# A change to a kernel

A Trainium2 kernel in Tile. Each change is traced through the code before it is run; then its result is given, and at the end why.

## The inputs

From the reference program:

~~~python
D_MODEL = 1024
BATCH = 1
SEQ = 512
DEPTH = 2
HG_HEADS = 4
HG_DIM = 64
HG_WIDTH = HG_HEADS * HG_DIM
HG_CHUNK = 64
ATT_HEADS = 4
ATT_DIM = 64
ATT_WIDTH = ATT_HEADS * ATT_DIM
IDX_HEADS = 8
IDX_DIM = 64
TOPK_MAX = 256
Q_BLOCK = 128
ROPE_THETA = 10000.0
SSM_HEADS = 8
SSM_HEADDIM = 64
SSM_WIDTH = SSM_HEADS * SSM_HEADDIM
SSM_GROUPS = 2
SSM_STATE = 128
SSM_CONV = 4
SSM_CHUNK = 128
CONV_CH = SSM_WIDTH + 2 * SSM_GROUPS * SSM_STATE
MIX_WIDTH = HG_WIDTH + ATT_WIDTH + SSM_WIDTH
IN_SPLITS = (HG_WIDTH, HG_WIDTH, HG_WIDTH, HG_WIDTH,
             ATT_WIDTH, ATT_DIM, ATT_DIM, IDX_HEADS * IDX_DIM, IDX_DIM, IDX_HEADS,
             SSM_WIDTH, CONV_CH, SSM_HEADS)
IN_WIDTH = (4 * HG_WIDTH + ATT_WIDTH + 2 * ATT_DIM + IDX_HEADS * IDX_DIM + IDX_DIM + IDX_HEADS
            + SSM_WIDTH + CONV_CH + SSM_HEADS)
D_FF = 2816
EPS = 1e-6
NEG_BIG = -1e30
kernel_name = "hybrid_hgrn2_dsa_ssd_macaron_adaln"
_drawn_inputs = setup_inputs
def setup_inputs(seed: int = 0) -> dict:
    key = jax.random.key(seed)
    ks = jax.random.split(key, 24)
    f32 = jnp.float32
    def nrm(k, shape, s):
        return jax.random.normal(k, shape, f32) * s
    x = nrm(ks[0], (BATCH, SEQ, D_MODEL), 1.0)
    c = nrm(ks[1], (BATCH, D_MODEL), 1.0)
    w_ada = nrm(ks[2], (DEPTH, D_MODEL, 9 * D_MODEL), 0.5 * D_MODEL ** -0.5)
    b_ada = nrm(ks[3], (DEPTH, 9 * D_MODEL), 0.02)
    norm_g = 1.0 + nrm(ks[4], (DEPTH, 3, D_MODEL), 0.05)
    w_ffn_gu = nrm(ks[5], (DEPTH, 2, D_MODEL, 2 * D_FF), D_MODEL ** -0.5)
    w_ffn_down = nrm(ks[6], (DEPTH, 2, D_FF, D_MODEL), D_FF ** -0.5)
    w_in = nrm(ks[7], (DEPTH, D_MODEL, IN_WIDTH), D_MODEL ** -0.5)
    w_out = nrm(ks[8], (DEPTH, MIX_WIDTH, D_MODEL), MIX_WIDTH ** -0.5)
    lb_logits = nrm(ks[9], (DEPTH, HG_WIDTH), 1.0)
    hg_norm_g = 1.0 + nrm(ks[10], (DEPTH, HG_WIDTH), 0.05)
    idx_k_norm_g = 1.0 + nrm(ks[11], (DEPTH, IDX_DIM), 0.05)
    idx_k_norm_b = nrm(ks[12], (DEPTH, IDX_DIM), 0.01)
    conv_w = nrm(ks[13], (DEPTH, SSM_CONV, CONV_CH), SSM_CONV ** -0.5)
    conv_b = nrm(ks[14], (DEPTH, CONV_CH), 0.01)
    dt0 = jnp.exp(jax.random.uniform(ks[15], (DEPTH, SSM_HEADS), f32, math.log(1e-3), math.log(1e-1)))
    dt_bias = dt0 + jnp.log(-jnp.expm1(-dt0))
    a_log = jnp.log(jax.random.uniform(ks[16], (DEPTH, SSM_HEADS), f32, 1.0, 16.0))
    d_skip = 1.0 + nrm(ks[17], (DEPTH, SSM_HEADS), 0.1)
    ssm_norm_g = 1.0 + nrm(ks[18], (DEPTH, SSM_WIDTH), 0.05)
    final_norm_g = 1.0 + nrm(ks[19], (D_MODEL,), 0.05)
    return {"x": x, "c": c, "w_ada": w_ada, "b_ada": b_ada, "norm_g": norm_g,
            "w_ffn_gu": w_ffn_gu, "w_ffn_down": w_ffn_down, "w_in": w_in, "w_out": w_out,
            "lb_logits": lb_logits, "hg_norm_g": hg_norm_g, "idx_k_norm_g": idx_k_norm_g,
            "idx_k_norm_b": idx_k_norm_b, "conv_w": conv_w, "conv_b": conv_b, "dt_bias": dt_bias,
            "a_log": a_log, "d_skip": d_skip, "ssm_norm_g": ssm_norm_g, "final_norm_g": final_norm_g}
def setup_inputs(seed=0):
    import zlib
    import numpy as np
    out = dict(_drawn_inputs(seed))
    spreads = {}
    factors = {'hg_norm_g': 7.421,
     'idx_k_norm_g': 8.0,
     'idx_k_norm_b': 8.0,
     'conv_b': 8.0,
     'd_skip': 3.173,
     'ssm_norm_g': 3.647}
    for name, (base, spread) in spreads.items():
        noise = np.random.default_rng([zlib.crc32(name.encode()), seed]).standard_normal(out[name].shape)
        drawn = base * np.exp(spread * noise) if base else spread * noise
        out[name] = __import__('jax').numpy.asarray(drawn.astype(out[name].dtype))
    for name, factor in factors.items():
        out[name] = (out[name] * factor).astype(out[name].dtype)
    return out
~~~

## The kernel

This version passes the check below. Parts that the changes do not touch are left out, as marked.

~~~python
import math
from contextlib import ExitStack
import numpy as np
import concourse.bacc as bacc
import concourse.bass as bass
import concourse.tile as tile
from concourse import mybir
from concourse.bass_utils import run_bass_kernel_spmd
F32 = mybir.dt.float32
F32R = mybir.dt.float32r
U8 = mybir.dt.uint8
AF = mybir.ActivationFunctionType
OP = mybir.AluOpType
AX = mybir.AxisListType
P = 128
D = 1024
S = 512
NF = D // P
NB = S // P
DEPTH = 2
DFF = 2816
NJ = DFF // P
EPS = 1e-6
NEG = -1e30
GONE = -3e38
TOPK = 128
IH = 8
# ... lines 28 to 37 stand in the diff
IDXLAT = 5.0
HP = 500
ORD = 'thas'
DORD = 'hiqvcCG'
HOLD = 2.5
RES = 4
EXLAT = 2.5
PTLAT = 4.5
STLAT = 10.0
DTAT = 'st'
IDXV = (1,)
LVE = 'VV'
LDG = 0
MTLAT = 12.0
KDLAT = 5.0
FP = (2,)
KT = (7, 10)
KO = (2, 3, 4, 5, 6, 7)
SLOTS = {"H": 16, "A": 14, "B": 9, "C": 18}
WBUF = 3
GF = (10, 11, 12)
NU = 18
DSPLIT = ((0, 6), (6, 11))
LEVELS = (64, 32, 16, 8, 4, 2, 1)
C_UP, C_LOW, C_NEG, C_COSF, C_SINF, C_COST, C_SINT, C_END = 0, 128, 256, 384, 896, 1408, 1536, 1664
V_BADA, V_NG, V_HGG, V_SSG, V_CW, V_CB, V_DS, V_END = 0, 72, 96, 98, 102, 134, 142, 146
R_KG, R_KB, R_DTB, R_ALOG, R_END = 0, 64, 128, 136, 144
def body(nc, tc, A):
    ctx = ExitStack()
    with ctx:
        pool = lambda name, bufs, **kw: ctx.enter_context(tc.tile_pool(name=name, bufs=bufs, **kw))
        cp = pool("consts", 1)
        wp = pool("weights", 4)
        ap = pool("acts", 1)
        sp = pool("small", 2)
        pm = pool("psmm", 2, space=bass.MemoryType.PSUM)
        pq = pool("pssm", 2, space=bass.MemoryType.PSUM)
        V, ACT, PE, GP = nc.vector, nc.scalar, nc.tensor, nc.gpsimd
        def act(tag, name, dt=F32, shape=(P, S)):
            return ap.tile(list(shape), dt, name=name, tag="act" + tag, bufs=SLOTS[tag])
        def mm(name, shape=(P, S)):
            return pm.tile(list(shape), F32, name=name, tag="mm")
        def sm(name, shape=(P, S)):
            return pq.tile(list(shape), F32, name=name, tag="sm", bufs=6)
        def pair(name):
            return [sm(name) for _ in range(2)]
        def blk(b):
            return slice(b * P, (b + 1) * P)
        with tc.high_priority(0):
            ident = cp.tile([P, P], F32, name="ident")
            nc.sync.dma_start(ident, A["ident"])
            cT = cp.tile([P, NF], F32, name="cT")
            nc.sync.dma_start(cT, A["cT"])
            vec = [cp.tile([P, V_END], F32, name=f"vec{l}") for l in range(DEPTH)]
# ... lines 92 to 100 stand in the diff
        negm = cst[:, C_NEG:C_NEG + P]
        cosF = cst[:, C_COSF:C_COSF + S]
        sinF = cst[:, C_SINF:C_SINF + S]
        cosT = cst[:, C_COST:C_COST + P].rearrange("p (b i) -> p b i", b=NB)
        sinT = cst[:, C_SINT:C_SINT + P].rearrange("p (b i) -> p b i", b=NB)
        fng = cp.tile([P, NF], F32, name="fng")
        masks = cp.tile([P, len(LEVELS), NB * 64], U8, name="masks")
        lbl = cp.tile([P, DEPTH, 2], F32, name="lbl")
        rows = [cp.tile([P, R_END], F32, name=f"rows{l}") for l in range(DEPTH)]
        def late_constants():
            nc.sync.dma_start(cst, A["cst"])
            nc.sync.dma_start(vec[1], A["vecs"][1])
            nc.sync.dma_start(fng, A["fng"])
            nc.sync.dma_start(lbl, A["lbl"])
            for l in range(DEPTH):
                nc.sync.dma_start(rows[l], A["rows"][l])
        ones = cp.tile([P, P], F32, name="ones")
        V.memset(ones, 1.0)
        mhalf = cp.tile([P, 16], F32, name="mhalf")
        V.memset(mhalf, -0.5)
        cond = cp.tile([P, NF], F32, name="cond")
        with tc.high_priority(0):
            ACT.activation(cond, cT, AF.Silu)
            crow = cp.tile([P, 2, S], F32, name="crow")
            for h in range(2):
                ps = mm("crowp")
                for k in range(4):
                    PE.transpose(ps[:, blk(k)], cond[:, 4 * h + k:4 * h + k + 1].to_broadcast([P, P]), ident)
                ACT.activation(crow[:, h], ps, AF.Copy)
        hst = [[cp.tile([P, P], F32, name=f"hst{i}{f}") for f in range(2)] for i in range(2)]
        for t in hst[0] + hst[1]:
            GP.memset(t, 0.0)
        lbs = cp.tile([P, DEPTH, 2, 2], F32, name="lbs")
# ... lines 134 to 140 stand in the diff
            V.tensor_add(t0, e0, e1)
            V.reciprocal(t0, t0)
            V.tensor_mul(e0, e0, t0)
            V.tensor_mul(e1, e1, t0)
            V.tensor_sub(lbs[:, 0, 0], e0, e0)
            V.tensor_add(t0, e0, e1)
            V.tensor_sub(lbs[:, 1, 0], t0, e0)
            for l in range(DEPTH):
                V.tensor_scalar(lbs[:, l, 1], lbs[:, l, 0], -1.0, 1.0, op0=OP.mult, op1=OP.add)
        mod = [cp.tile([P, NU, 4], F32, name=f"mod{l}") for l in range(DEPTH)]
# ... lines 151 to 189 stand in the diff
        ssq_t = {}
        def sumsq(f, h=slice(0, S), tag="C", eng=GP):
            sq = act(tag, "sq")
            ACT.activation(sq[:, h], X[f][:, h], AF.Square)
            if f == 0:
                ssq_t["t"] = sq
            else:
                (eng if f < NF - 1 else V).tensor_add(ssq_t["t"][:, h], ssq_t["t"][:, h], sq[:, h])
        def update(f, ps, gate, nxt, done, h=slice(0, S)):
            V.scalar_tensor_tensor(X[f][:, h], ps[:, h], gate, X[f][:, h], op0=OP.mult, op1=OP.add)
            if done:
                sumsq(f, h)
            if nxt:
                xsplit(*nxt, f)
        def scaled_x(f, h):
            ACT.activation(X[f][:, h], X[f][:, h], AF.Copy, scale=fng[:, f:f + 1])
        def finish(h, prb):
            rb = act("C", "rb", shape=(P, HS))
            ACT.activation(rb, prb, AF.Copy)
            for f in range(0, NF, 2):
                t = act("C", "fin", shape=(P, 2, HS))
                V.tensor_mul(t[:, 0], X[f][:, h], prb)
                if f in FP:
                    GP.tensor_mul(t[:, 1], X[f + 1][:, h], rb)
                else:
                    V.tensor_mul(t[:, 1], X[f + 1][:, h], prb)
                (nc.sync, nc.scalar)[f // 2 % 2].dma_start(A["out"][:, f:f + 2, h], t)
        def rstd(bs, tag):
            n = len(bs)
            ps = tag("msps", (P, n))
            for i, b in enumerate(bs):
                PE.matmul(ps[:, i:i + 1], ssq_t["t"][:, blk(b)], ones[:, 0:1], start=True, stop=True)
            rs = sp.tile([P, n], F32, name="rs")
            ssq_t["mean"] = V.tensor_scalar(rs, ps, 1.0 / D, EPS, op0=OP.mult, op1=OP.add).ins
            GP.tensor_tensor(rs, rs, mhalf[:, :n], op=OP.pow)
            return rs
        def spread_rows(rs, tag):
            n = rs.shape[-1]
            rb = tag("rsb", (P, n * P))
            for i in range(n):
                PE.transpose(rb[:, blk(i)], rs[:, i:i + 1].to_broadcast([P, P]), ident)
            return rb
        def first_tiles():
            hh = [act("H", "hhi", F32R) for f in range(NF)]
            hl = [act("H", "hlo", F32R) for f in range(NF)]
            return hh, hl
        ahead = []
        def xsplit(l, i, f):
            hi, lo = act("H", "xhi", F32R), act("H", "xlo", F32R)
            g = gsc[l][:, i, f:f + 1]
            ACT.activation(hi, X[f], AF.Copy, scale=g)
            V.scalar_tensor_tensor(lo, X[f], g, hi.bitcast(F32), op0=OP.mult, op1=OP.subtract)
            ahead.append((hi, lo))
        def lead(l, i, ws, ps):
            ts = []
            if LDG:
                with tc.high_priority(WAHEAD):
                    for wh, wl, raw in ws:
                        r4 = raw.rearrange("p (a b m) -> p a b m", a=4, b=2)
                        GP.tensor_tensor(r4, r4,
                                         mod[l][:, i * 6:i * 6 + 4, 1::2][:, :, :, None].to_broadcast([P, 4, 2, P]),
                                         op=OP.mult)
                        r = act("A", "shw", shape=(P, P))
                        V.tensor_reduce(r, raw.rearrange("p (q m) -> p m q", q=NF), axis=AX.X, op=OP.add)
                        ts.append(r)
            else:
                with tc.high_priority(WAHEAD):
                    for wh, wl, raw in ws:
                        t = act("A", "shw", shape=(P, P))
                        V.tensor_scalar(t, raw[:, blk(0)], shift_of(l, i, 0), None, op0=OP.mult)
                        for q in range(1, NF):
                            V.scalar_tensor_tensor(t, raw[:, blk(q)], shift_of(l, i, q), t, op0=OP.mult, op1=OP.add)
                        ts.append(t)
            pb = sm("pb", (P, 2))
            with tc.manual_schedule(engines={mybir.EngineType.PE}):
                for k, (xh, xl) in enumerate(ahead):
                    if k == KR[0]:
                        rs = rstd(range(NB), sm)
                    if k == KR[1]:
                        rb = act("C", "rb")
                        ACT.activation(rb, spread_rows(rs, sm), AF.Copy)
                    for (wh, wl, _), p in zip(ws, ps):
                        mm3(p, wh[:, blk(k)], wl[:, blk(k)], xh, xl, k == 0, k == NF - 1)
            for c, t in enumerate(ts):
                PE.matmul(pb[:, c:c + 1], t, ones[:, 0:1], start=True, stop=True)
            ahead.clear()
            sb = sp.tile([P, 2], F32, name="sb")
            V.tensor_copy(sb, pb)
            hh, hl, tt = [], [], []
            with tc.manual_schedule(engines={mybir.EngineType.DVE}):
                for f in range(NF + 1):
                    if f < NF:
                        hi, t = act("H", "hhi", F32R), act("C", "ht")
                        V.scalar_tensor_tensor(t, X[f], gsc[l][:, i, f:f + 1], rb, op0=OP.mult, op1=OP.mult)
                        ACT.activation(hi, t, AF.Identity, bias=shift_of(l, i, f))
                        hh.append(hi)
                        tt.append(t)
                    if f:
                        lo = act("H", "hlo", F32R)
                        V.scalar_tensor_tensor(lo, tt[f - 1], shift_of(l, i, f - 1), hh[f - 1].bitcast(F32),
                                               op0=OP.add, op1=OP.subtract)
                        hl.append(lo)
            return hh, hl, sb, rb
        def weights(src, n, keep=False, eng=None):
            with tc.high_priority(max(0, min(WAHEAD, tc.cur_priority - floor[0]))):
                raw = wp.tile([P, n], F32, name="wraw", tag="wraw")
                nc.sync.dma_start(raw, src)
                hi = wp.tile([P, n], F32R, name="whi", tag="whi", bufs=WBUF)
                lo = wp.tile([P, n], F32R, name="wlo", tag="wlo", bufs=WBUF)
                ACT.activation(hi, raw, AF.Copy)
                (eng or V).tensor_sub(lo, raw, hi.bitcast(F32))
            return (hi, lo, raw) if keep else (hi, lo)
        clk = [0.0]
        def tick(us):
            clk[0] += us
        def weave(dense, chains):
            when = lambda e: e[0]() if callable(e[0]) else e[0]
            src, todo = [0.0, dense], [[0.0, g] for g in chains]
            while src or todo:
                live = todo + ([src] if src else [])
                e = next((e for e in live if when(e) <= clk[0]), None)
                if e is None:
                    e = min(live, key=when)
                    assert when(e) < math.inf
                    clk[0] = when(e)
                r = next(e[1], e)
                if r is not e:
                    e[0] = r if callable(r) else clk[0] + (r or 0.0)
                elif e is src:
                    src = None
                else:
                    todo.remove(e)
        def mm3(ps, wh, wl, xh, xl, first, last):
            tick(0.681)
            PE.matmul(ps, wh, xh, start=first, stop=False)
            PE.matmul(ps, wh, xl, start=False, stop=False)
# ... lines 326 to 398 stand in the diff
                        pg, pu = mm("pg"), sm("pu")
                        with tc.issue_after(floor[1]):
                            wg, wu = [weights(A["wgu"][l, w, j, g], 1024) for g in range(2)]
                        for (wh, wl), ps in ((wg, pg), (wu, pu)):
# ... lines 403 to 414 stand in the diff
                    hi = act("A", "ahi", F32R)
                    if jj % 2 == 0:
                        lo2 = act("B", "alo", F32R, (P, 2, S))
# ... lines 418 to 426 stand in the diff
                for f in range(NF):
                    pd = mm("pd")
                    ws = [weights(A["wdn"][l, w, hf, f, :, j0 * P:j1 * P], (j1 - j0) * P) for j0, j1 in DSPLIT]
                    def down(h, j0, j1):
                        for j in range(j0, j1):
                            g = j >= DSPLIT[1][0]
                            wh, wl = ws[g]
                            c = blk(j - DSPLIT[g][0])
                            mm3(pd[:, h], wh[:, c], wl[:, c], ah[j][:, h], al[j][:, h], j == 0, j == n - 1)
                    gate = gate_of(l, i, f)
                    if hf == 0 or nxt or f < NF - 1:
                        down(slice(0, S), 0, n)
                        update(f, pd, gate, nxt if hf else None, hf)
                        if hf and nxt is None:
                            scaled_x(f, slice(0, S))
                    else:
                        with tc.manual_schedule(engines={mybir.EngineType.PE}):
                            down(half(0), 0, n)
                            update(f, pd, gate, None, hf, half(0))
                            scaled_x(f, half(0))
                            pd = mm("pd")
                            down(half(1), 0, KT[0])
                            rs = rstd((0, 1), sm)
                            down(half(1), KT[0], KT[1])
                            prb = spread_rows(rs, sm)
                            down(half(1), KT[1], n)
                            update(f, pd, gate, None, hf, half(1))
                            rs = rstd((2, 3), sm)
                            scaled_x(f, half(1))
                            with tc.issue_after(ssq_t["mean"]):
                                finish(half(0), prb)
                            finish(half(1), spread_rows(rs, sm))
                    next(side, None)
# ... lines 460 to 463 left out
        def mixer(l, nxt):
            iqp = pair("pq")
            hh, hl, sb, rb = lead(l, 1, [weights(A["winF"][l, 2 + c], 1024, True) for c in range(2)], iqp)
            with tc.manual_schedule(engines={mybir.EngineType.PE}):
                mixer_woven(l, nxt, iqp, hh, hl, sb, rb)
        def mixer_woven(l, nxt, iqp, hh, hl, sb, rb):
            vc, rw = vec[l], rows[l]
            at = {}
# ... lines 472 to 474 left out
            def mark(k, lat):
                at[k] = clk[0] + lat
            def need(*ks):
                return lambda: max(at.get(k, math.inf) for k in ks)
# ... lines 479 to 482 left out
            def fm(c):
                wh, wl = weights(A["winF"][l, c], 1024, eng=GP if c in GF else None)
                ps = mm("pf")
                for k in range(NF):
                    mm3(ps, wh[:, blk(k)], wl[:, blk(k)], hh[k], hl[k], k == 0, k == NF - 1)
                    yield
                return ps
            def tm_group(name, n, kc, evac):
                ws = [weights(A[name][l, q], kc * n) for q in range(NF // kc)]
                for bp in range(2):
                    pp = mm("pt", (P, 2, n))
                    for kk in range(NF):
                        wh, wl = ws[kk // kc]
                        k = kk % kc
                        wk = slice(k * n, (k + 1) * n)
                        for u in range(2):
                            b = 2 * bp + u
                            o = pp[:, u]
                            first = kk == 0 and u == 0
                            last = kk == NF - 1 and u == 1
                            g = dict(skip_group_check=True)
                            PE.matmul(o, hh[kk][:, blk(b)], wh[:, wk], start=first, stop=False, **g)
                            PE.matmul(o, hl[kk][:, blk(b)], wh[:, wk], start=False, stop=False, **g)
                            PE.matmul(o, hh[kk][:, blk(b)], wl[:, wk], start=False, stop=last, **g)
# ... lines 507 to 509 left out
            def rope_fm(ps, c=None, tag="A"):
                raw = act(tag, "rraw")
                if c is None:
                    ACT.activation(raw, ps, AF.Copy)
                else:
                    tc.keep_in_program_order(V.tensor_mul(raw, ps, rb))
                    ACT.activation(raw, raw, AF.Identity, bias=sb[:, c:c + 1])
                o = act(tag, "rope")
                for q in range(4):
                    d = q ^ 1
                    nc.scalar.dma_start(o[32 * q:32 * q + 32], raw[32 * d:32 * d + 32])
                V.tensor_tensor(o, o, sinF, op=OP.mult)
                GP.tensor_tensor(raw, raw, cosF, op=OP.mult)
                V.tensor_add(o, o, raw)
                return o
            kv = sp.tile([P, NB, 208], F32, name="kv", bufs=1)
            ak, av, ik, iw, dtr = (kv[:, :, c0:c1] for c0, c1 in ((0, 64), (64, 128), (128, 192), (192, 200), (200, 208)))
            iqr, aqr, kr_ = [], [], []
            def keys():
                V.tensor_scalar(iw, iw, IH ** -0.5 * 64 ** -0.5, None, op0=OP.mult)
                mean = sp.tile([P, NB], F32, name="lnm")
                V.tensor_reduce(mean, ik, axis=AX.X, op=OP.add)
                V.tensor_scalar(mean, mean, 1.0 / 64, None, op0=OP.mult)
                V.tensor_tensor(ik, ik, bc(mean, NB, 64), op=OP.subtract)
                lsq = act("A", "lsq", shape=(P, NB, 64))
                ACT.activation(lsq, ik, AF.Square)
                var = sp.tile([P, NB], F32, name="lnv")
                V.tensor_reduce(var, lsq, axis=AX.X, op=OP.add)
                V.tensor_scalar(var, var, 1.0 / 64, EPS, op0=OP.mult, op1=OP.add)
                GP.tensor_tensor(var, var, mhalf[:, :NB], op=OP.pow)
                V.tensor_tensor(ik, ik, bc(var, NB, 64), op=OP.mult)
                V.tensor_tensor(ik, ik, rw[:, None, R_KG:R_KG + 64].to_broadcast([P, NB, 64]), op=OP.mult)
                V.tensor_tensor(ik, ik, rw[:, None, R_KB:R_KB + 64].to_broadcast([P, NB, 64]), op=OP.add)
                t1 = sp.tile([P, NB, 32], F32, name="rt1")
                for src in (ik, ak):
                    kr = act("A", "kr", shape=(P, NB, 2, 64))
                    x1, x2 = src[:, :, 0:32], src[:, :, 32:64]
                    o1, o2 = kr[:, :, 0, 0:32], kr[:, :, 0, 32:64]
                    V.tensor_tensor(t1, x2, sinT, op=OP.mult)
                    V.tensor_tensor(o1, x1, cosT, op=OP.mult)
                    V.tensor_tensor(o1, o1, t1, op=OP.subtract)
                    V.tensor_tensor(t1, x1, sinT, op=OP.mult)
                    V.tensor_tensor(o2, x2, cosT, op=OP.mult)
                    V.tensor_tensor(o2, o2, t1, op=OP.add)
                    ACT.activation(kr[:, :, 1], kr[:, :, 0], AF.Copy)
                    kr_.append(kr)
# ... lines 556 to 560 left out
            def d_forget():
                kf.append(act("B", "kf", shape=(P, 2, S)))
                lf.append(act("B", "lf", shape=(P, 2, S)))
                for f in range(2):
# ... lines 565 to 567 left out
                    ACT.activation(k_, ps, AF.Sigmoid, scale=-1.0)
                    ub = lbs[:, l, 1, f:f + 1]
                    V.tensor_scalar(l_, l_, ub, lbs[:, l, 0, f:f + 1], op0=OP.mult, op1=OP.add)
# ... lines 571 to 600 left out
            def d_conv():
                for f in range(NF):
                    ps = yield from fm(10 + f)
                    raw, t = act("C", "xraw"), act("C", "xbc")
# ... lines 605 to 637 left out
            def topk():
# ... lines 639 to 652 left out
                last = [0.0]
# ... lines 654 to 683 left out
            def select():
                for j in range(1, NB):
# ... lines 686 to 689 left out
                    for r in range(TOPK // 8):
                        first = V.max(m8, acc[:, :n])
# ... lines 692 to 709 left out
            def hgrn():
# ... lines 711 to 743 left out
                ready = clk[0] + 6.0
                for li, m in enumerate(LEVELS):
                    xl = cur
# ... lines 747 to 762 left out
                    ready = nready
# ... lines 764 to 786 left out
                last = clk[0] + KDLAT
                for b in range(NB):
                    yield need_pair(last)
                    last = clk[0] + STLAT
# ... lines 791 to 825 left out
                    sq = sp.tile([P, 4, 64], F32, name="hsq")
# ... lines 827 to 834 left out
            def attends():
# ... lines 836 to 838 left out
                for j in range(NB):
# ... lines 840 to 842 left out
                    bias = negm if j == 0 else selb[j][:, :n]
# ... lines 844 to 899 left out
            def ssd():
# ... lines 901 to 942 left out
                def decays(b):
# ... lines 944 to 974 left out
                    for g in range(2):
                        mt = mts[:, g]
                        for r in range(4):
# ... lines 978 to 981 left out
                            else:
                                ACT.activation(mt[:, r], pr[g][:, blk(r)], AF.Relu, scale=-1.0,
                                               bias=acs[:, b, h:h + 1])
# ... lines 985 to 987 left out
                def outputs(b, prev, xdt, bt, mts, ready):
# ... lines 989 to 1018 left out
                    for g in range(2):
                        sq = sp.tile([P, 256], F32, name="ssq", bufs=1)
# ... lines 1021 to 1053 left out
            def ysplit(f0, tag):
# ... lines 1055 to 1060 left out
                for f in (f0, f0 + 1):
                    ps = pp[f - f0]
                    if tag == "B":
                        t = act("B", "yhl", F32R, (P, 2, S))
                        hi, lo = t[:, 0], t[:, 1]
                    else:
                        hi, lo = act(tag, "yhi", F32R), act(tag, "ylo", F32R)
# ... lines 1068 to 1076 left out
            def halves(name):
# ... lines 1078 to 1083 left out
            def project(ks, tile, load, nxt, last):
                for f in range(NF):
                    if not last and f == RES:
                        yield need("tail")
                    wh, wl, off = load(f)
# ... lines 1089 to 1115 left out
        spread = lambda us: [v for u in us for v in (0, u)]
# ... lines 1117 to 1152 left out
def lay_out(x, c, w_ada, b_ada, norm_g, w_ffn_gu, w_ffn_down, w_in, w_out, lb_logits, hg_norm_g,
            idx_k_norm_g, idx_k_norm_b, conv_w, conv_b, dt_bias, a_log, d_skip, ssm_norm_g, final_norm_g):
    C = np.ascontiguousarray
    fm = lambda v: v.reshape(-1, P).T
    I = {}
# ... lines 1158 to 1167 left out
    vecs, rows = [], []
# ... lines 1169 to 1182 left out
    hq, hf, hi, hg, aq, ak, av, iq, ik, iw, sz, sxbc, sdt = np.split(
# ... lines 1184 to 1202 left out
def build(I):
    nc = bacc.Bacc("TRN2", target_bir_lowering=False, num_devices=1,
                   dynamic_dma_scratch_size=2048)
    A = {k: nc.dram_tensor(k, v.shape, mybir.dt.from_np(v.dtype), kind="ExternalInput").ap() for k, v in I.items()}
    A["out"] = nc.dram_tensor("out", (P, NF, S), F32, kind="ExternalOutput").ap()
# ... lines 1208 to 1213 left out
    I = lay_out(**{k: np.asarray(v) for k, v in inputs.items()})
# ... lines 1215 to 1218 left out
~~~

## The check

Each version is built for the chip and then run in the instruction-level simulator with its race detector on. The run must end, and the outputs must be finite and agree with the reference within bounds. A version can fail by a data race, a semaphore race, a deadlock, NaN or inf, wrong values, a read of memory that it has not written, or a refusal by the build. The simulator fills memory that was never written with NaN and refuses most reads of bytes that still belong to an earlier tile. Tile gives a tile its slot at its first write; tiles of one tag take their slots in the order in which the code first writes them, while other ready work may be reordered; a deadlock over slots is found when the kernel is built.

## Change 1, to the kernel above

~~~diff
--- before.py
+++ after.py
@@ -28,10 +28,16 @@
 AH = 4
 SH = 8
 WAHEAD = 3000
-SEQ = "xwxwxwxxxxx"
-WE = (1, 0, 0, 1)
+EV = "s0 x0 w0 w1 s1 x1 w2 s2 x2 w3 s3 x3 w4 s4 x4 x5 s5 x6 x7 s6 s7 h0 w5 h1 w6 h2 w7 h3 h4 h5 h6 h7"
+BYTES = {"s": 0.52, "h": 0.52, "x": 0.26, "w": 0.52}
+RATE = 0.39
+DMA0 = 4.6
 KR = (4, 5)
 NA = 8
+AW = "BwwBwwB"
+RT = (2.0, 4.0)
+SQL = 1.5
+MANUAL = ("PE", "DVE", "Activation", "SP")
 SPACE = 1.6
 LEVLAT = 6.0
 ATTLAT = 6.5
@@ -92,9 +98,7 @@
             nc.sync.dma_start(vec[0], A["vecs"][0])
             X = []
             for f in range(NF):
-                t = cp.tile([P, S], F32, name=f"x{f}")
-                nc.sync.dma_start(t, A["xT"][:, f, :])
-                X.append(t)
+                X.append(cp.tile([P, S], F32, name=f"x{f}"))
         cst = cp.tile([P, C_END], F32, name="cst")
         upm = cst[:, C_UP:C_UP + P]
         lowm = cst[:, C_LOW:C_LOW + P]
@@ -134,7 +138,7 @@
         def lower_bounds():
             w = cp.tile([P, 4, 2], F32, name="lbw")
             e0, e1, t0 = w[:, 0], w[:, 1], w[:, 2]
-            V.tensor_tensor(t0, lbl[:, 0], lbl[:, 1], op=OP.max)
+            tc.keep_in_program_order(V.tensor_tensor(t0, lbl[:, 0], lbl[:, 1], op=OP.max))
             V.tensor_tensor(e0, lbl[:, 0], t0, op=OP.subtract)
             V.tensor_tensor(e1, lbl[:, 1], t0, op=OP.subtract)
             ACT.activation(w[:, 0:2], w[:, 0:2], AF.Exp)
@@ -151,39 +155,29 @@
         gsc = [cp.tile([P, 3, NF], F32, name=f"gsc{l}") for l in range(DEPTH)]
         gate_of = lambda l, i, f: mod[l][:, i * 6 + 4 + f // 4, f % 4:f % 4 + 1]
         shift_of = lambda l, i, f: mod[l][:, i * 6 + f // 2, 2 * (f % 2) + 1:2 * (f % 2) + 2]
-        def ada(l, u, first=False):
+        def ada(l, u):
             part = sp.tile([P, 4, 2], F32, name="adap", bufs=3)
             for q in range(8):
                 c, h = divmod(q, 2)
                 raw = act("C", "adaw")
-                dma = nc.sync.dma_start(raw, A["wada"][l, u, q]).ins
-                if first:
-                    floor[1] = dma
+                nc.sync.dma_start(raw, A["wada"][l, u, q])
                 V.scalar_tensor_tensor(raw, raw, 1.0, crow[:, h], op0=OP.mult, op1=OP.mult,
                                        accum_out=part[:, c, h:h + 1])
-                if first and q % 4 == 3:
-                    ada_fin(l, u, part, (c - 1, c + 1))
-                    yield
-            if not first:
-                ada_fin(l, u, part, (0, 4))
-        def ada_fin(l, u, part, cs):
-            c0, c1 = cs
-            m = mod[l][:, u, c0:c1]
-            V.tensor_add(m, part[:, c0:c1, 0], part[:, c0:c1, 1])
-            V.tensor_add(m, m, vec[l][:, V_BADA + 4 * u + c0:V_BADA + 4 * u + c1])
+            m = mod[l][:, u, :]
+            V.tensor_add(m, part[:, :, 0], part[:, :, 1])
+            V.tensor_add(m, m, vec[l][:, V_BADA + 4 * u:V_BADA + 4 * u + 4])
             i, r = divmod(u, 6)
             if r < 4:
-                f0, f1 = 2 * r + c0 // 2, 2 * r + c1 // 2
+                f0, f1 = 2 * r, 2 * r + 2
                 o = V_NG + i * NF
-                V.scalar_tensor_tensor(gsc[l][:, i, f0:f1], mod[l][:, u, c0:c1:2], 1.0,
+                V.scalar_tensor_tensor(gsc[l][:, i, f0:f1], mod[l][:, u, 0:4:2], 1.0,
                                        vec[l][:, o + f0:o + f1], op0=OP.add, op1=OP.mult)
             elif i != 1:
                 V.tensor_scalar(m, m, 0.5, None, op0=OP.mult)
         def ada_side(items):
             for it in items:
                 if it:
-                    for _ in ada(*it):
-                        pass
+                    ada(*it)
                 yield
         HS = S // 2
         half = lambda th: slice(th * HS, (th + 1) * HS)
@@ -326,73 +320,228 @@
             PE.matmul(ps, wl, xh, start=False, stop=last)
         floor = [0, None]
         def begin(pre):
-            with tc.high_priority(0):
-                for f in range(NF):
-                    sumsq(f, tag="A", eng=V)
-                rs = rstd(range(NB), mm)
-                rb = act("A", "rb")
-                ACT.activation(rb, spread_rows(rs, mm), AF.Copy)
-                hh, hl = first_tiles()
-                W = {}
-                def product(k, j):
+            first = {}
+            with tc.high_priority(0), tc.manual_schedule(engines=set(getattr(mybir.EngineType, e) for e in MANUAL)):
+                part = cp.tile([P, NF, 2], F32, name="part0")
+                b1 = cp.tile([P, 4, 2], F32, name="bada1")
+                V.tensor_scalar(b1, vec[0][:, V_BADA:V_BADA + 16].rearrange("p (u c) -> p u c", u=4)[:, :, 0::2],
+                                1.0, None, op0=OP.add)
+                tiles = [(0, 0), (0, 1), (1, 0), (1, 1), (2, 0), (2, 1), (3, 0), (3, 1)]
+                NL = 5
+                bank = [sm("pgu") for _ in range(6)]
+                bank += [None, None]
+                ss = mm("ssq")
+                W, XK, HK, raws, here, g_ok = {}, {}, {}, {}, set(), set()
+                av, todo, pend, cnt = {}, [], [], [0] * 8
+                t = dict(dve=5.0, dma=DMA0, pe=7.0)
+                nada = [0]
+                def dve(us, at=0.0):
+                    t["dve"] = max(t["dve"], at) + us
+                    return t["dve"]
+                def flush(keep=()):
+                    for f in pend[:]:
+                        pend.remove(f)
+                        f()
+                def product(n, k):
+                    if bank[n] is None:
+                        bank[n] = mm("pgu")
+                    wh, wl = W[n]
+                    xh, xl = (XK if n < NL else HK)[k]
                     b = blk(k % 4)
-                    for (wh, wl), ps in zip(W[j], pre[j]):
-                        mm3(ps, wh[k // 4][:, b], wl[k // 4][:, b], hh[k], hl[k], k == 0, k == NF - 1)
-                units = [ada(0, u, True) for u in range(4)]
-                k = 0
-                for step in SEQ:
-                    if step == "x":
-                        next(units[k // 2], None)
-                        t = act("A", "ht")
-                        GP.tensor_mul(t, X[k], rb)
-                        g = dict(scale=gsc[0][:, 0, k:k + 1], bias=shift_of(0, 0, k))
-                        ACT.activation(hh[k], t, AF.Identity, **g)
-                        ACT.activation(t, t, AF.Identity, **g)
-                        V.tensor_sub(hl[k], t, hh[k].bitcast(F32))
-                        for j in W:
-                            product(k, j)
-                        k += 1
+                    mm3(bank[n], wh[k // 4][:, b], wl[k // 4][:, b], xh, xl, cnt[n] == 0, cnt[n] == NF - 1)
+                    cnt[n] += 1
+                def pump(until):
+                    while todo and t["pe"] < until:
+                        c = [e for e in todo if e[0] <= until]
+                        if not c:
+                            break
+                        e = min(c, key=lambda e: e[1:3])
+                        todo.remove(e)
+                        t["pe"] = max(t["pe"], e[0]) + e[3]
+                        e[4]()
+                def ready(n, k):
+                    if n in W and k in (XK if n < NL else HK):
+                        at = max(av[("w", n)], av[("x" if n < NL else "h", k)]) + 0.15
+                        todo.append((at, 2 if n < NL else 1, (k, n), 0.681, lambda: product(n, k)))
+                def got_w(n):
+                    for k in range(NF):
+                        ready(n, k)
+                def got_x(k):
+                    for n in range(NL):
+                        ready(n, k)
+                def got_h(k):
+                    for n in range(NL, 8):
+                        ready(n, k)
+                def square(k):
+                    sq = act("A", "sq")
+                    ACT.activation(sq, X[k], AF.Square)
+                    def go():
+                        PE.matmul(ss, ones, sq, start=k == 0, stop=k == NF - 1)
+                        if k == NF - 1:
+                            root()
+                    todo.append((t["dma"] + SQL, 0, (k, 0), 0.87, go))
+                rbv = []
+                def root():
+                    rows_ = act("A", "rows")
+                    ACT.activation(rows_, ss, AF.Copy)
+                    def turn():
+                        ms = mm("msps")
+                        for b in range(NB):
+                            PE.transpose(ms[:, blk(b)], rows_[:, blk(b)], ident)
+                        rs = sp.tile([P, NB], F32, name="rs")
+                        V.tensor_scalar(rs, ms[:, 0::P], 1.0 / D, EPS, op0=OP.mult, op1=OP.add)
+                        GP.tensor_tensor(rs, rs, mhalf[:, :NB], op=OP.pow)
+                        def spread():
+                            rb = act("C", "rb")
+                            ACT.activation(rb, spread_rows(rs, mm), AF.Copy)
+                            rbv.append(rb)
+                        todo.append((t["pe"] + RT[1], 0, (9, 0), 0.44, spread))
+                    todo.append((t["pe"] + RT[0], 0, (8, 0), 0.44, turn))
+                def split_x(k):
+                    tag = "H" if k < 6 else "C"
+                    hi, lo = act(tag, "xhi", F32R), act(tag, "xlo", F32R)
+                    g = gsc[0][:, 0, k:k + 1]
+                    ACT.activation(hi, X[k], AF.Copy, scale=g)
+                    def low():
+                        V.scalar_tensor_tensor(lo, X[k], g, hi.bitcast(F32), op0=OP.mult, op1=OP.subtract)
+                        av[("x", k)] = dve(0.745)
+                        XK[k] = (hi, lo)
+                        got_x(k)
+                    pend.append(low)
+                def ada_chunk(k, h):
+                    n = nada[0]
+                    nada[0] += 1
+                    if AW[n % len(AW)] == "w":
+                        raw = wp.tile([P, 1024], F32, name="adaw", tag="wraw")
                     else:
-                        j = len(W)
-                        if j < 2:
-                            pre[j] = mm("pg"), sm("pu")
-                        else:
-                            t = pair("pgu")
-                            pre[j] = tuple(t)
-                        W[j] = [first_weights(A["wgu"][0, 0, j, g], WE[j], j > 1) for g in range(2)]
-                        for q in range(k):
-                            product(q, j)
+                        raw = act("B", "adaw", F32, (P, 2, S)).rearrange("p q s -> p (q s)")
+                    c = 2 * (k % 2) + h
+                    floor[1] = nc.sync.dma_start(raw.rearrange("p (q s) -> p q s", q=2),
+                                                 A["wada"][0, k // 2, 2 * c:2 * c + 2].rearrange("q p s -> p q s")).ins
+                    V.scalar_tensor_tensor(raw, raw, 1.0, crow.rearrange("p q s -> p (q s)"), op0=OP.mult, op1=OP.mult,
+                                           accum_out=part[:, k, h:h + 1])
+                    dve(1.22, t["dma"])
+                def weight(n):
+                    j, g = tiles[n]
+                    src = A["wgu"][0, 0, j, g]
+                    if n < NL:
+                        raw = [act("C", "fraw") for _ in range(2)]
+                        for q in range(2):
+                            nc.sync.dma_start(raw[q], src[:, q * S:(q + 1) * S])
+                        raws[n] = raw
+                    else:
+                        r = wp.tile([P, 1024], F32, name="wraw", tag="wraw")
+                        nc.sync.dma_start(r, src)
+                        raw = [r[:, :S], r[:, S:]]
+                    if n <= NL:
+                        hi = [act("A", "fw", F32R) for _ in range(2)]
+                        l2 = act("B", "fw", F32R, (P, 2, S))
+                        lo = [l2[:, 0], l2[:, 1]]
+                    else:
+                        a = wp.tile([P, 1024], F32R, name="whi", tag="whi", bufs=WBUF)
+                        b = wp.tile([P, 1024], F32R, name="wlo", tag="wlo", bufs=WBUF)
+                        hi, lo = [[v[:, :S], v[:, S:]] for v in (a, b)]
+                    for q in range(2):
+                        ACT.activation(hi[q], raw[q], AF.Copy)
+                    def low():
+                        for q in range(2):
+                            V.tensor_sub(lo[q], raw[q], hi[q].bitcast(F32))
+                        W[n] = (hi, lo)
+                        av[("w", n)] = dve(1.4)
+                        got_w(n)
+                    pend.append(low)
+                def shift_x(n):
+                    ht = act("C", "ht")
+                    V.scalar_tensor_tensor(ht, X[n], gsc[0][:, 0, n:n + 1], rbv[0], op0=OP.mult, op1=OP.mult)
+                    dve(0.745)
+                    flush()
+                    hi, lo = act("H", "hhi", F32R), act("H", "hlo", F32R)
+                    ACT.activation(hi, ht, AF.Identity, bias=shift_of(0, 0, n))
+                    hh.append(hi)
+                    hl.append(lo)
+                    def low():
+                        V.scalar_tensor_tensor(lo, ht, shift_of(0, 0, n), hi.bitcast(F32), op0=OP.add, op1=OP.subtract)
+                        av[("h", n)] = dve(0.745)
+                        HK[n] = (hi, lo)
+                        got_h(n)
+                    pend.append(low)
+                hh, hl, wait_h = [], [], []
+                for e in EV.split():
+                    kind, n = e[0], int(e[1])
+                    t["dma"] += BYTES[kind] / RATE
+                    if kind == "x":
+                        nc.sync.dma_start(X[n], A["xT"][:, n, :])
+                        square(n)
+                        flush()
+                    elif kind == "w":
+                        weight(n)
+                        last = pend.pop()
+                        flush()
+                        pend.append(last)
+                    elif kind == "s":
+                        ada_chunk(n, 0)
+                        V.scalar_tensor_tensor(gsc[0][:, 0, n:n + 1], part[:, n, 0:1], b1[:, n // 2, n % 2:n % 2 + 1],
+                                               vec[0][:, V_NG + n:V_NG + n + 1], op0=OP.add, op1=OP.mult)
+                        dve(0.15)
+                        flush()
+                        g_ok.add(n)
+                    else:
+                        ada_chunk(n, 1)
+                        o = V_BADA + 4 * (n // 2) + 2 * (n % 2) + 1
+                        V.tensor_add(shift_of(0, 0, n), part[:, n, 1:2], vec[0][:, o:o + 1])
+                        dve(0.15)
+                        flush()
+                        wait_h.append(n)
+                    while rbv and wait_h:
+                        shift_x(wait_h.pop(0))
+                    if kind == "x":
+                        here.add(n)
+                    if kind in "xs" and n in g_ok and n in here:
+                        split_x(n)
+                    pump(t["dve"])
+                while wait_h:
+                    pump(t["dve"] + 0.5) if rbv else pump(t["pe"] + 1.0)
+                    if rbv:
+                        shift_x(wait_h.pop(0))
+                flush()
+                pump(1e9)
+            for n, (j, g) in enumerate(tiles):
+                pre.setdefault(j, []).append(bank[n])
+                if n < NL:
+                    first.setdefault(j, []).append(raws[n])
             floor[0] = tc.cur_priority
-            return hh, hl
-        def first_weights(src, eng, big):
-            raw = wp.tile([P, 1024], F32, name="wraw", tag="wraw")
-            nc.sync.dma_start(raw, src)
-            hi, lo = [], []
-            if big:
-                h = wp.tile([P, 1024], F32R, name="whi", tag="whi", bufs=WBUF)
-                t = wp.tile([P, 1024], F32R, name="wlo", tag="wlo", bufs=WBUF)
-                hi, lo = [[v[:, :512], v[:, 512:]] for v in (h, t)]
-            else:
-                t = act("B", "fw", F32R, (P, 2, S))
-                hi, lo = [act("A", "fw", F32R) for _ in range(2)], [t[:, 0], t[:, 1]]
-            for q in range(2):
-                c = slice(q * 512, (q + 1) * 512)
-                ACT.activation(hi[q], raw[:, c], AF.Copy)
-                (V if eng else GP).tensor_sub(lo[q], raw[:, c], hi[q].bitcast(F32))
-            return hi, lo
+            return hh, hl, rbv[0], first
+        def shifts(l, i, halves):
+            ts = []
+            for raw in halves:
+                t = act("A", "shw", shape=(P, P))
+                V.tensor_scalar(t, raw[0][:, blk(0)], shift_of(l, i, 0), None, op0=OP.mult)
+                for q in range(1, NF):
+                    V.scalar_tensor_tensor(t, raw[q // 4][:, blk(q % 4)], shift_of(l, i, q), t, op0=OP.mult, op1=OP.add)
+                ts.append(t)
+            pb = mm("pb", (P, 2))
+            for c, t in enumerate(ts):
+                PE.matmul(pb[:, c:c + 1], t, ones[:, 0:1], start=True, stop=True)
+            sb = sp.tile([P, 2], F32, name="sb")
+            V.tensor_copy(sb[:, :len(ts)], pb[:, :len(ts)])
+            return sb
         def ffn(l, w, side, nxt):
             i = 2 * w
             n = NJ // 2
             pre = {}
+            seq = [list(range(n)), list(range(n, 2 * n))]
             if l == 0 and i == 0:
-                hh, hl = begin(pre)
+                hh, hl, rb, first = begin(pre)
+                seq[0] = [3, 0, 4, 1, 5, 2, 6, 7, 8, 9, 10]
             else:
+                first = {}
                 pre[0] = mm("pg"), sm("pu")
                 hh, hl, sb, rb = lead(l, i, [weights(A["wgu"][l, w, 0, g], 1024, True) for g in range(2)], pre[0])
             for hf in range(2):
-                ah, al = [], []
-                for jj in range(n):
-                    j = hf * n + jj
+                ah, al = {}, {}
+                for jj, j in enumerate(seq[hf]):
+                    if j in first:
+                        sb = shifts(l, i, first[j])
                     if j in pre:
                         pg, pu = pre[j]
                     else:
@@ -403,12 +552,15 @@
                             for k in range(NF):
                                 mm3(ps, wh[:, blk(k)], wl[:, blk(k)], hh[k], hl[k], k == 0, k == NF - 1)
                     a = act("C", "a")
-                    if j == 0 and (l or i):
-                        u = act("C", "u")
+                    if j in first or j == 0:
                         V.tensor_mul(a, pg, rb)
-                        V.tensor_mul(u, pu, rb)
                         ACT.activation(a, a, AF.Silu, bias=sb[:, 0:1])
-                        V.scalar_tensor_tensor(a, u, sb[:, 1:2], a, op0=OP.add, op1=OP.mult)
+                        if j in first and len(first[j]) == 1:
+                            V.tensor_mul(a, a, pu)
+                        else:
+                            u = act("C", "u")
+                            V.tensor_mul(u, pu, rb)
+                            V.scalar_tensor_tensor(a, u, sb[:, 1:2], a, op0=OP.add, op1=OP.mult)
                     else:
                         ACT.activation(a, pg, AF.Silu)
                         V.tensor_mul(a, a, pu)
@@ -418,9 +570,9 @@
                     lo = lo2[:, jj % 2]
                     ACT.activation(hi, a, AF.Copy)
                     V.tensor_sub(lo, a, hi.bitcast(F32))
-                    ah.append(hi)
-                    al.append(lo)
-                    if l == 0 and i == 0 and j == 0:
+                    ah[j - hf * n] = hi
+                    al[j - hf * n] = lo
+                    if l == 0 and i == 0 and j == 5:
                         with tc.issue_after(floor[1]):
                             late_constants()
                     next(side, None)
~~~

### Trace

1. The hunks in order:
 - Constants: `EV`, `BYTES`, `RATE=0.39`, `DMA0=4.6`, `RT=(2.0, 4.0)`, `SQL`, `MANUAL` replace `SEQ` and `WE`.
 - The X DMAs move out of setup.
 - `lower_bounds` pins one VectorE op in program order.
 - `ada` becomes a plain function.
 - `begin` is rewritten. It uses 6 `sm` banks plus `mm` banks, tags H, A, B, C, `wraw`, `whi` and `wlo`, and a Python clock that fixes the order of PE calls.
 - `first_weights` goes and `shifts` comes in.
 - `ffn` takes `seq`, `first`, and dicts for `ah` and `al`. `late_constants` moves to j == 5.

2. Is every X, scale and shift written before it is read? `EV` holds x0..x7, s0..s7, w0..w7 and h0..h7 once each. `split_x(n)` runs only when n is in both `g_ok` and `here`. `gsc[0][:, 0, n]` is written at s, and `shift_of(0, 0, n)` at h before `shift_x(n)`. The scale columns of `mod[0]` units 0..3 stay unwritten, but the printed readers use `gsc` or the odd columns. This closes.

3. PSUM: six `sm` banks serve n=0..5. The two `mm` banks serve `ss`, then `ms`, then `rsb` (after `rows_` has read `ss`), then bank[6] and bank[7]. Those last two first appear in products that need `HK`, hence after `rbv`. In `ffn`, j=3 goes first and frees both `mm` banks before `pb`. j=2 has one raw, so the gate is scaled by `rb` and the up half is plain. No fault.

4. Tag C (18): 10 `fraw` + 4 (x6, x7) + `rb` + two `ht` = 17. Tag A (14): 12 `fw` plus `rows`, with at most two `sq` live beside 10 `fw` earlier. Tag B (9): six `fw` plus passing `adaw`. All fit.

5. Tag H (16): `split_x` takes 12 tiles for k=0..5, and `shift_x` takes 16 that live through the FFN. So each hhi/hlo pair after the second needs an x pair whose five products (n=0..4) come on PE before the new pair's own products. The question is whether `pump` emits them in time, so its clock has to be run by hand.

6. DMA clock: s, w and h each add 1.333, x adds 0.667. DVE and PE clocks:
 - s0: dve 7.303. w0 flushes x0: 8.048. w1 flushes w0: 9.448, sq0 makes pe 8.97.
 - s1: dve 13.37, P(k0,n0), pe 10.279. x1: sq1, 13.637. w2: dve 14.115, k0n1, 14.318.
 - s2: dve 16.885, k1n0, k1n1, pe 15.68. x2: sq2, 16.97. w3: dve 17.63, k0n2, 17.716.
 - s3: dve 20.4, k1n2, k2n0..2, pe 20.44. w4: dve 21.145, sq3, 21.31.
 - s4: dve 23.915, k0n3, k1n3, k2n3, k3n0, pe 24.034.
 - x5: dve 24.66, sq4, 24.904. s5: dve 26.03, sq5, k0n4, 26.455. x6: dve 26.775, sq6, 27.325.
 - s6: dve 28.145, sq7, 28.195, so `turn` is due at 30.195.
 - s7: dve 30.26, and `turn` (priority 0) is taken: pe 30.635.

7. A first reading would date `spread` with RT[0], giving 32.635. The line is `todo.append((t["pe"] + RT[1], 0, (9, 0), 0.44, spread))`, so it is due at 34.635.
 - h0: dve 32.375, k1n4, k2n4, k3n1, pe 32.678.
 - h1: dve 35.145, `spread` at 35.075, k3n2, pe 35.756.
 - w6: shifts 0 and 1 run, dve 38.78. PE emits k3n3, k3n4, k4n0, k4n1, k4n2, pe 39.161. The h0 products are due at 38.93, after this pump's limit.
 
 Left for x: k4n3, k4n4, all of k5, k6 and k7.

8. From here h products carry priority 1 and x products 2 (`2 if n < NL else 1`), and `min(c, key=lambda e: e[1:3])` picks an h whenever one is due by `until`, even if PE idles meanwhile.
 - h2: dve 41.64. h0n5, h0n6, h1n5, pe 41.726.
 - w7: dve 42.385. h1n6, 42.407.
 - h3: dve 45.9. h0n7 is due at 45.305 and has the least key: pe 45.986.
 - h4: dve 48.76. h1n7, h2n5..7, h3n5, pe 49.391.
 - h5: dve 51.62. h3n6, h3n7, h4n5 (due 51.025), pe 51.706.
 
 No x product is emitted in any of these.

9. At h6, `flush()` writes hlo(5) before `shift_x(6)`. H then holds hhi(0..5) and hlo(0..5), 12 tiles, plus xhi/xlo for k=4 and k=5, 4 tiles, each still with readers to come: 16 of 16. `shift_x(6)` then issues `ACT.activation(hi, ht, AF.Identity, bias=shift_of(0, 0, n))` as the first write of hhi(6), which needs a seventeenth slot.

10. Can PE release one independently? The next PE code is h4n6, h4n7, h5n5 in h6's pump, then h5n6, h5n7, h6n5 in h7's pump (limit 57.34, h6 due 56.745). The final `pump(1e9)` issues h6n6, h6n7 and h7n5..7 before k4n3. `MANUAL` holds PE and Activation in that order. So h6n5 waits for hhi(6), hhi(6) waits for an H slot, the slot waits for k4n3, and k4n3 stands behind h6n5 on PE. The cycle is closed. It does not hang on the tight 0.065 margin of `turn` in chip time, because this clock is Python arithmetic and gives the same order on each build.

11. Remaining places: `shifts` reads raws in C still held for j=0, 1, 2, with `sb` as wide as `ts`, fine. `late_constants` now follows four `next(side)` calls. Whether those read `lbl` or `vec[1]` stands in left-out lines, so nothing rests on it. `accum_out` into `part` columns is an fp32 VectorE form already used. `ms[:, 0::P]` is a strided PSUM read of 4 elements, legal.

12. Weighing: the only fault found is the H slot cycle at hhi(6), fixed by program order and met while building, ahead of any value comparison. The main uncertainty is the length of the hand-run clock. For k4 to be free, two more x products would be needed before h6, and for k5 five more before h7. The forecast is that the build finds a deadlock over slots.

Verdict before the run: it deadlocks (chance of passing: 14 in 100).

### Result

The version deadlocked.

~~~text
DeadlockException: Deadlock detected!
Tile whi_683 (needed by I-685, InstActivation from kernel.py::293) is waiting for a slot of tag 'whi' (without tag= or offset=, a tile's tag is its name) of pool 'weights' (bufs=3); all of that tag's slots are held by whi_379, whi_433, whi_677.
Tile hhi_507 (needed by I-509, InstActivation from kernel.py::459) is waiting for a slot of tag 'actH' of pool 'acts' (bufs=16); all of that tag's slots are held by hhi_387, hhi_393, hhi_418, hhi_449, hhi_463, hhi_488, hlo_388, hlo_394, hlo_419, hlo_450, hlo_464, hlo_489, xhi_287, xhi_299, xlo_288, xlo_300.
Tile wraw_933 (needed by I-934, InstDMACopy from kernel.py::290) is waiting for a slot of tag 'wraw' (without tag= or offset=, a tile's tag is its name) of pool 'weights' (bufs=4); all of that tag's slots are held by wraw_681, wraw_804, wraw_810, wraw_927.
If the tiles on a line above must be live at the same time, raise bufs= for their tag or give some of them another tag.
  line 1367, in kernel: nc = build(I)
  line 1360, in build: with tile.TileContext(nc, schedule_with_timeline_sim=True) as tc:
~~~

## Trying a fix

Steps 9 and 10 found this: hhi_507 is hhi(6), and xhi_287, xlo_288, xhi_299, xlo_300 are the k=4 and k=5 pairs among the 16 actH holders. The waits for whi_683 and wraw_933 likely follow. PE must take the x products before h6.

~~~diff
--- before.py
+++ after.py
@@ -363,5 +363,5 @@
                     if n in W and k in (XK if n < NL else HK):
                         at = max(av[("w", n)], av[("x" if n < NL else "h", k)]) + 0.15
-                        todo.append((at, 2 if n < NL else 1, (k, n), 0.681, lambda: product(n, k)))
+                        todo.append((at, 1 if n < NL else 2, (k, n), 0.681, lambda: product(n, k)))
                 def got_w(n):
                     for k in range(NF):
~~~

Every x product due now precedes every h product, and none needs an h tile. By the same clock k4n3 and k4n4 go out at h2, k5n4 at h3, so hhi(6) and hhi(7) find slots. Tag C still peaks at 17 of 18, since x6 and x7 were counted as held. The PSUM order is unchanged. The main risk is a second fault behind this one, in the reordered FFN or the moved late_constants. Chance of passing: 77 in 100.

The patched version passed the check.

The run confirms that the `actH` cycle is gone and that the waits on `whi` and `wraw` followed from it; the patched version was not run on a chip. The patch cures the fault. "PE must take the x products before h6" asks too much: k=4 must precede the h6 products, and k=5 the h7 products. The swap also puts k=6 and k=7 first, which hold no `actH` slot, and gives up the precedence of h products.

## Why change 1 failed

Tiles of one tag get their slots in the order of their first writes, and where `manual_schedule` fixes PE's order, a new tile's first PE reader must stand behind the last PE readers of the tiles whose slots it takes. In `begin` that order comes from the keys in `pump`, which know nothing of slots.

Before the change, `begin` put no x pairs in tag `actH`: `first_tiles` took the 16 hhi and hlo tiles alone. `lead` does reuse the slots of `ahead`, but its code issues all of those products before its first hhi is written.

On a chip. The build stops while the instructions are being ordered, so no program exists and nothing reaches a chip.

The trace in hindsight. The forecast was right. Steps 8 to 10 decided it, and they hold: priority 1 over 2 starves k4n3, and hhi(6) asks for slot 17 of 16.

Recounted, the clock agrees: `turn` due 30.195 against 30.26, `spread` due 34.635, PE at 39.161 after w6, h5 ending at 51.706, h6n5 due 56.745 against 57.34.

The pass shows that step 3's banks and step 4's tags suffice in the patched version, which leaves their allocations unchanged, but not that each peak was counted exactly. Step 11 left open the `side` calls before `late_constants`, because their lines are left out; the patched version keeps that placement and passes. The trace did not foresee the `whi` and `wraw` lines.

To carry over. When a Python-side priority queue fixes the order of a manually scheduled engine, run it by hand and check that this engine's last uses of each old tile are issued before its first instruction that depends on the new tile that must reuse the slot.
